# A change to a kernel

A Trainium2 kernel in raw Bass. Each change is traced through the code before it is run; then its result is given, and at the end why.

## The inputs

From the reference program:

~~~python
D_MODEL = 1024
BATCH = 1
SEQ = 256
DEPTH = 1
A_HEADS = 8
A_HEAD_DIM = 64
A_WIDTH = A_HEADS * A_HEAD_DIM
MOBA_BLOCK = 256
MOBA_TOPK = 3
MOBA_QCHUNK = 128
M_HEADS = 4
M_HEAD_DIM = 128
M_WIDTH = M_HEADS * M_HEAD_DIM
M_CONV = 4
M_CHUNK = 64
N_EXPERTS = 32
TOP_K = 4
D_FF = 1024
SWIGLU_LIMIT = 7.0
SWIGLU_ALPHA = 1.702
MOE_BLOCK = 256
ROPE_THETA = 10000.0
EPS = 1e-6
NEG = -1e30
IN_SIZES = (A_WIDTH, A_WIDTH, A_WIDTH, M_WIDTH, M_WIDTH, M_WIDTH, M_WIDTH, M_HEADS, M_HEADS, D_MODEL, D_MODEL)
IN_SPLITS = tuple(sum(IN_SIZES[:i + 1]) for i in range(len(IN_SIZES) - 1))
IN_COLS = sum(IN_SIZES)
kernel_name = 'hybrid_moba_mlstm_moe_block'
_drawn_inputs = setup_inputs
def setup_inputs(seed: int = 0) -> dict:
    key = jax.random.key(seed)
    ks = jax.random.split(key, 18)
    f32 = jnp.float32
    L = DEPTH
    def nrm(k, shape, scale):
        return jax.random.normal(k, shape, f32) * scale
    return {
        'x': nrm(ks[0], (BATCH, SEQ, D_MODEL), 1.0),
        'norm_mix_w': 1.0 + nrm(ks[1], (L, D_MODEL), 0.02),
        'w_in': nrm(ks[2], (L, D_MODEL, IN_COLS), D_MODEL ** -0.5),
        'm_conv_w': nrm(ks[3], (L, M_CONV, 2 * M_WIDTH), M_CONV ** -0.5),
        'm_conv_b': nrm(ks[4], (L, 2 * M_WIDTH), 0.01),
        'm_gate_bias': jnp.concatenate([nrm(ks[5], (L, M_HEADS), 0.1),
                                        3.0 + 3.0 * jax.random.uniform(ks[6], (L, M_HEADS), f32)], axis=-1),
        'm_head_norm_w': 1.0 + nrm(ks[7], (L, M_WIDTH), 0.02),
        'w_branch': nrm(ks[8], (L, A_WIDTH + M_WIDTH, D_MODEL), A_WIDTH ** -0.5),
        'w_out': nrm(ks[9], (L, D_MODEL, D_MODEL), D_MODEL ** -0.5),
        'norm_ffn_w': 1.0 + nrm(ks[10], (L, D_MODEL), 0.02),
        'w_router': nrm(ks[11], (L, D_MODEL, N_EXPERTS), D_MODEL ** -0.5),
        'b_router': nrm(ks[12], (L, N_EXPERTS), 0.01),
        'w_mlp1': nrm(ks[13], (L, N_EXPERTS, D_MODEL, 2 * D_FF), D_MODEL ** -0.5),
        'b_mlp1': nrm(ks[14], (L, N_EXPERTS, 2 * D_FF), 0.01),
        'w_mlp2': nrm(ks[15], (L, N_EXPERTS, D_FF, D_MODEL), D_FF ** -0.5),
        'b_mlp2': nrm(ks[16], (L, N_EXPERTS, D_MODEL), 0.01),
        'norm_final_w': 1.0 + nrm(ks[17], (D_MODEL,), 0.02),
    }
def setup_inputs(seed=0):
    import zlib
    import numpy as np
    out = dict(_drawn_inputs(seed))
    spreads = {}
    factors = {'m_conv_b': 3.531,
     'm_head_norm_w': 2.82,
     'b_mlp1': 8.0,
     'b_mlp2': 8.0,
     'norm_final_w': 2.869}
    for name, (base, spread) in spreads.items():
        noise = np.random.default_rng([zlib.crc32(name.encode()), seed]).standard_normal(out[name].shape)
        drawn = base * np.exp(spread * noise) if base else spread * noise
        out[name] = __import__('jax').numpy.asarray(drawn.astype(out[name].dtype))
    for name, factor in factors.items():
        out[name] = (out[name] * factor).astype(out[name].dtype)
    return out
~~~

## The kernel

This version passes the check below. Parts that the changes do not touch are left out, as marked.

~~~python
from contextlib import ExitStack
import numpy as np
import concourse.bass as bass
from concourse import mybir
F32 = mybir.dt.float32
F32R = mybir.dt.float32r
BF16 = mybir.dt.bfloat16
I32 = mybir.dt.int32
ALU = mybir.AluOpType
ACT = mybir.ActivationFunctionType
AX = mybir.AxisListType.X
P = 128
S = 256
TT = S // P
D = 1024
KB = D // P
AH, ADH = 8, 64
MH, MDH = 4, 128
AW = AH * ADH
MW = MH * MDH
CONV = 4
# ... lines 22 to 30 left out
EPS = 1e-6
NEG = -1e30
N = 512
O_MI = 3 * AW + 4 * MW
O_G = O_MI + 2 * MH
SLICES = ["mq", "mk", "mv", "aq", "ak", "av", "mo", "ga0", "ga1", "gm0", "gm1"]
# ... lines 37 to 43 stand in the diff
Q_OUT = Q_BRANCH + 4
Q_MOE = Q_OUT + 4
ITEMS = E + S * TOPK // C
PER_EXPERT = 12
assert RING == PER_EXPERT
MIX_RING = 7
HI_RING = 4
# ... lines 51 to 53 left out
assert SLOTS[Q_BRANCH:Q_MOE] == list(range(8)) and MIX_RING + 1 + Q_BRANCH % HI_RING == 10
ROWS = 4
# ... lines 56 to 101 left out
def slot_of(q):
    return SLOTS[q]
def build(nc, x, norm_mix_w, w_in, m_conv_w, m_conv_b, m_gate_bias, m_head_norm_w, w_branch, w_out,
          norm_ffn_w, w_router, b_router, w_mlp1, b_mlp1, w_mlp2, b_mlp2, norm_final_w, table, out):
    with ExitStack() as ctx:
        def sb(name, shape, dt=F32):
            return ctx.enter_context(nc.sbuf_tensor(name, shape, dt))
        def sem(name):
            return ctx.enter_context(nc.semaphore(name))
# ... lines 111 to 118 left out
        xs = sb("xs", [P, TT, D])
        xn = sb("xn", [P, TT, D])
        rows = sb("rows", [60, P])
        cols = sb("cols", [P, 60])
        gbias = sb("gbias", [MH, 2])
        wr = sb("wr", [P, KB, E])
        brt = sb("brt", [P, E])
        st = sb("st", [P, 16])
# ... lines 127 to 140 left out
        xhi = nc.alloc_sbuf_tensor_at("xhi", [P, KB, S], F32R, offset=xhi_at)
        xlo = nc.alloc_sbuf_tensor_at("xlo", [P, KB, S], F32R, offset=base + 4 * SLOT * MIX_RING)
# ... lines 143 to 163 left out
        hm = sb("hm", [P, TT, MH, MDH])
# ... lines 165 to 206 left out
        y_hi = nc.alloc_sbuf_tensor_at("moe_y_hi", [P, N], F32R, offset=y_at)
        y_lo = nc.alloc_sbuf_tensor_at("moe_y_lo", [P, N], F32R, offset=y_at + 4 * N)
# ... lines 209 to 212 left out
        mlo = merged_tile("merged_lo", ((xhi_at + 4 * 8 * P, xhi_at + 4 * 12 * P), (y_at + 4 * N, pre_at + 4 * 4 * P)))
# ... lines 214 to 216 left out
        b2t = sb("b2t", [P, N])
        slot_gate = st[:, 12:13]
        b1raw = xn[0:PIECES * E, :, :].rearrange("p t n -> p (t n)")
        moe = xn[:, :, :].rearrange("p t n -> p (t n)")
        xgT = moe[:, 0:N].rearrange("p (j g s) -> p j g s", j=4, g=2)
        xg = moe[:, N:2 * N]
        lin = moe[:, 2 * N:3 * N]
        sig = moe[:, 3 * N:4 * N]
        actv = sig
        actT = smo[:, 1, :].rearrange("p (j c) -> p j c", j=4)
        oneh = hm[:, :, 0, 0:C]
        gated = hm[:, :, 1, :]
# ... lines 229 to 235 stand in the diff
        once_landed = sem("place_used_once_landed")
        piece_landed = {i: landed[(i - 2) % 8] for i in range(CHUNKS)}
        half_landed = {3: landed[4], 5: landed[5]}
        slots_used = sem("slots_used")
        hi_ready, hi_used, lo_ready = sem("w_hi_ready"), sem("w_hi_used"), sem("w_lo_ready")
# ... lines 241 to 244 left out
        xh_even, xh_odd, xlow = sem("x_hi_even"), sem("x_hi_odd"), sem("x_lo")
        sumsq, meansq, root, rstd = sem("sumsq"), sem("meansq"), sem("root"), sem("rstd")
        xn_ready = sem("xn_ready")
        rows_turned, cols_ready = sem("rows_turned"), sem("cols_ready")
        xT_turned, xT_even, xT_odd = sem("xT_turned"), sem("xT_even"), sem("xT_odd")
        early_step = sem("vector_engine_early_steps")
# ... lines 251 to 285 left out
        out_sem = sem("out_stored")
        ident = cst[:, K_ID:K_ID + P]
        ones = cst[:, K_ONES:K_ONES + P]
        def wcol(i):
            return cols[:, i:i + 1]
# ... lines 291 to 296 stand in the diff
            return xlo_as_raw[:, :] if slot_of(u) == MIX_RING else rlo[:, slot_of(u), :]
        def hi_flat(u):
            if u >= Q_OUT:
                return ohi[u - Q_OUT][:, :, :].rearrange("p b n -> p (b n)")
            return whi[:, u % HI_RING].rearrange("p k n -> p (k n)")
        def by_k(flat):
            return flat.rearrange("p (k n) -> p k n", n=N)
        w_in2, w_branch2, w_out2 = w_in[0], w_branch[0], w_out[0]
        block = ctx.enter_context(nc.Block())
# ... lines 306 to 312 stand in the diff
                    sp.dma_start(cst[:, K_ID + P:K_END], table[:, K_ID + P:K_END]).then_inc(s_cst, 16)
                if u == 5:
                    sp.dma_start(wr[:, :, :], w_router[0].rearrange("(k p) n -> p k n", p=P)).then_inc(s_wr, 16)
                    sp.dma_start(brt[:, :], b_router[0:1, :].broadcast_to([P, E])).then_inc(s_wr, 16)
                if u == MIX_RING:
                    sp.dma_start(wfc[:, :, :], norm_ffn_w[0].rearrange("(g q j) -> q g j", g=2, j=ROWS)).then_inc(s_wfc, 16)
                if u >= MIX_RING:
# ... lines 320 to 326 stand in the diff
            for j in range(4):
                n, br = j // 2, 1 - j % 2
                sp.wait_ge(slots_used, Q_BRANCH + j - MIX_RING + 1)
                src = w_branch2[br * 4 * P:(br + 1) * 4 * P, n * N:(n + 1) * N].rearrange("(k p) n -> p k n", p=P)
                sp.dma_start(raw(Q_BRANCH + j), src).then_inc(landed[slot_of(Q_BRANCH + j)], 16)
            for j in range(4):
                n, half = j // 2, j % 2
                if j < 3:
                    sp.wait_ge(slots_used, Q_OUT + j - MIX_RING + 1)
                else:
                    sp.wait_ge(hi_used, Q_BRANCH)
                src = w_out2[half * 4 * P:(half + 1) * 4 * P, n * N:(n + 1) * N].rearrange("(k p) n -> p k n", p=P)
                sp.dma_start(raw(Q_OUT + j), src).then_inc(landed[slot_of(Q_OUT + j)], 16)
            def load(e, i, place, pieces=1):
                if i < 4:
                    g, half = i // 2, i % 2
                    src = w_mlp1[0, e, g * N:(g + 1) * N, :].rearrange("(p s) n -> p (s n)", s=ROWS)
                    src = src[:, half * 2 * SLOT:(half + 1) * 2 * SLOT]
                else:
                    src = w_mlp2[0, e].rearrange("(p s) n -> p (s n)", s=2 * ROWS)[:, (i - 4) * 2 * SLOT:(i - 3) * 2 * SLOT]
# ... lines 347 to 352 left out
                elif pieces == 2:
                    at = [0, SLOT, SLOT + FF, 2 * SLOT] if i in half_landed else [0, SLOT, 2 * SLOT]
                    for a, b, done in zip(at, at[1:], (place_landed[place], piece_landed[i], half_landed.get(i))):
                        sp.dma_start(places[place].rearrange("p a n -> p (a n)")[:, a:b], src[:, a:b]).then_inc(done, 16)
                elif place is None:
                    sp.dma_start(once[:, :, :].rearrange("p a n -> p (a n)"), src).then_inc(once_landed, 16)
                else:
                    sp.dma_start(places[place].rearrange("p a n -> p (a n)"), src).then_inc(place_landed[place], 16)
            def wait_freed(after, i):
                sp.wait_ge(slots_used, after * PER_EXPERT + (Q_MOE - PER_EXPERT + 2 * i + 2))
            def load_quad(e, g, place):
                if g < 2:
                    src = w_mlp1[0, e, g * N:(g + 1) * N, :].rearrange("(p s) n -> p (s n)", s=ROWS)
                else:
                    src = w_mlp2[0, e].rearrange("(p s) n -> p (s n)", s=2 * ROWS)
                sp.dma_start(quads[place].rearrange("p a n -> p (a n)"), src).then_inc(place_landed[place], 16)
            sp.wait_ge(p_turned, AH)
            load(0, 0, 0)
            def load_half(e, i, place, k):
                if i < 4:
                    src = w_mlp1[0, e, i // 2 * N:(i // 2 + 1) * N, :].rearrange("(p s) n -> p (s n)", s=ROWS)
                    at = (i % 2 * 2 + k) * SLOT
                else:
                    src, at = w_mlp2[0, e].rearrange("(p s) n -> p (s n)", s=2 * ROWS), ((i - 4) * 2 + k) * SLOT
                sp.dma_start(places[place][:, k, :], src[:, at:at + SLOT]).then_inc(place_landed[place], 16)
            sp.wait_ge(slots_used, Q_BRANCH + 1)
            load_half(0, 1, 1, 0)
            load_half(0, 4, 4, 0)
            sp.wait_ge(slots_used, Q_BRANCH + 2)
            load_half(0, 1, 1, 1)
            load_half(0, 4, 4, 1)
            sp.wait_ge(slots_used, Q_BRANCH + 3)
            load_half(0, 2, 2, 0)
            load_half(0, 3, 3, 0)
            sp.wait_ge(slots_used, Q_OUT)
# ... lines 388 to 419 left out
            for e in range((EXTRA_LAST + CHUNKS - 1) // CHUNKS):
                after = sp.value_load(first_item[0:1, e + 1:e + 2], min_val=1, max_val=ITEMS - 1)
                for i in range(CHUNKS):
# ... lines 423 to 426 left out
                    if m // CHUNKS not in QUADS:
                        if m in HALVED:
                            for k in range(2):
                                sp.wait_ge(slots_used, after * PER_EXPERT + (Q_MOE - PER_EXPERT + k + 1))
# ... lines 431 to 445 left out
            for t in range(TT):
                for n in range(2):
                    sp.wait_ge(normed, 2 * t + n + 1)
                    cut = slice(n * N, (n + 1) * N)
                    sp.dma_start(out[0, t * P:(t + 1) * P, cut], xn[:, t, cut]).then_inc(out_sem, 16)
            sp.wait_ge(out_sem, 16 * 2 * TT)
        @block.gpsimd
        def _(pool):
# ... lines 454 to 459 left out
            pool.wait_ge(slots_used, Q_MOE)
            pool.memset(y_hi[:, :].bitcast(F32), 0.0).then_inc(yw_zero, 1)
            pool.memset(y_lo[:, :].bitcast(F32), 0.0).then_inc(yw_zero, 1)
        @block.scalar
        def _(act):
            act.dma_start(rows[0:8, :], norm_mix_w[0].rearrange("(a b) -> a b", b=P)).then_inc(s_rows, 16)
            act.dma_start(rows[8:16, :], norm_ffn_w[0].rearrange("(a b) -> a b", b=P)).then_inc(s_rows, 16)
# ... lines 467 to 480 stand in the diff
                for j in range(2):
                    src = B[2 * (n % 2) + j][:, :]
                    dst = outs(j)
                    if len(dst.shape) == 3:
                        src = src.rearrange("p (a b) -> p a b", a=dst.shape[1])
                    nc.scalar.activation(dst, src, func).then_inc(taken[name], 1)
            def split(*units):
                for u in units:
# ... lines 489 to 510 stand in the diff
            split(2, 3)
            act.wait_ge(s_cst, 16)
            nc.scalar.activation(sel2[:, :], cst[0:64, K_SEL:K_SEL + MH * P], ACT.Copy).then_inc(sel_ready, 1)
            split(4)
            act.wait_ge(grow, 4)
            nc.scalar.activation(gr[:, 3, :], gr[:, 2, :], ACT.Exp, scale=-1.0).then_inc(gexp, 1)
# ... lines 517 to 519 left out
            def first_tap(g):
                act.wait_ge(taken["mk" if g else "mq"], 2)
                act.wait_ge(pads, 3)
                for b in range(MH * g, MH * (g + 1)):
                    nc.scalar.activation(mqk[:, b, :], pre[:, b, CONV - 1:CONV - 1 + S], ACT.Identity,
                                         scale=wcol(CONV_W + 2 * MH * (CONV - 1) + b), bias=wcol(CONV_B + b))\
                      .then_inc(tap, 1)
            first_tap(0)
            split(5)
            take("mk", lambda j: pre[:, MH + 2 * j:MH + 2 * j + 2, 3:3 + S])
            first_tap(1)
            split(6)
# ... lines 532 to 539 left out
            for g in range(2):
                act.dma_start(b2t[g * C:g * C + E, :], b_mlp2[0, :, g * N:(g + 1) * N]).then_inc(b2_in, 16)
# ... lines 542 to 546 left out
            for h in range(MH):
                off = B[4 + h // 2][:, (h % 2) * S + P:(h % 2) * S + 2 * P]
                for b, (src, s0) in enumerate(((dg[:, 2 * h, :], 0), (off, 0), (dg[:, 2 * h + 1, :], 1))):
                    nc.scalar.activation(wm[:, h, b, :], src, ACT.Exp, bias=gcol[:, 0, s0, h:h + 1]).then_inc(wexp, 1)
# ... lines 551 to 554 left out
            nc.scalar.activation(hs[:, 2, :, :], hs[:, 1, :, :], ACT.Sqrt).then_inc(hroot, 1)
# ... lines 556 to 562 left out
            def softmax(h):
# ... lines 564 to 566 left out
                for t in range(TT):
                    lo, hi = (0, P) if t == 0 else (P, 3 * P)
                    nc.scalar.activation(ps[:, h % 4, lo:hi], B[4 + h % 4][:, lo:hi], ACT.Exp,
                                         bias=am[:, h, 1, t:t + 1], scale=ADH ** -0.5,
                                         accum_out=am[:, h, 2, t:t + 1]).then_inc(probs, 1)
            def take_pT(h):
# ... lines 573 to 575 left out
                nc.scalar.activation(pt[:, h % 4, :], B[4 + h % 4][:, 0:3 * P], ACT.Copy).then_inc(pT_ready, 1)
# ... lines 577 to 588 left out
            for part in range(PIECES):
                act.dma_start(b1raw[part * E:(part + 1) * E, :], b_mlp1[0]).then_inc(b1_in, 16)
            act.dma_start(wfin[:, :], norm_final_w.rearrange("(a d) -> a d", a=1).broadcast_to([P, D])).then_inc(s_small2, 16)
            split(22)
            take("gm0", lambda j: sgm[:, j, 0:N], ACT.Sigmoid)
            for h in range(4, AH):
                take_pT(h)
            split(23, 24, 25)
            take("gm1", lambda j: sgm[:, j, N:D], ACT.Sigmoid)
            act.wait_ge(mbc, MH + 1)
            split(26)
            act.wait_ge(apv, 4)
            split(27, 28, 29)
            def b1_piece(part, ready):
                act.wait_ge(b1_step, ready)
                rows_of = slice(0, (PIECES, 2, 1)[part] * E)
                nc.scalar.activation(b1p[rows_of, :], b1raw[rows_of, :], ACT.Copy).then_inc(b1_ready, 1)
            def merged_hi(t, n):
                act.wait_ge(mg_turned, 2 * n + t + 1)
                nc.scalar.activation(mhi[t][n][:, :, :], B[4 + 2 * t + n][:, :].rearrange("p (k s) -> p k s", k=4),
                                     ACT.Copy).then_inc(mgT_ready, 1)
            def square(t, n):
                act.wait_ge(resid, 2 * n + t + 1)
# ... lines 612 to 618 stand in the diff
                act.wait_ge(sumsq, TT + TT + t + 1)
                act.wait_ge(meansq, TT + t + 1)
                nc.scalar.activation(st[:, 4 + t:5 + t], st[:, 9 + 2 * t:10 + 2 * t], ACT.Sqrt, scale=1.0 / D,
                                     bias=st[:, 2 + t:3 + t]).then_inc(root, 1)
            merged_hi(0, 0)
# ... lines 624 to 628 left out
            preload(ACT.Sqrt)
            act.wait_ge(slots_used, Q_OUT)
            square(0, 0)
            b1_piece(2, 3)
            act.wait_ge(sumsq, TT + 1)
# ... lines 634 to 637 left out
            act.wait_ge(sumsq, TT + 2)
# ... lines 639 to 645 left out
            for t in range(TT):
                nc.scalar.activation(lg[:, t, 2, :], lg[:, t, 0, :], ACT.Exp, bias=mx8[:, t, 8:9]).then_inc(rexp, 1)
            def take_xg(ready):
                act.wait_ge(gath, ready)
                nc.scalar.activation(xg.rearrange("p (s q) -> p s q", s=ROWS),
                                     B[6][:, :].rearrange("p (q s) -> p s q", s=ROWS), ACT.Copy).then_inc(xg_out, 1)
            take_xg(1)
            for t in range(TT):
                for g in range(2):
                    nc.scalar.activation(B[2 * t + g][:, :], xs[:, t, g * N:(g + 1) * N], ACT.Copy).then_inc(opened, 1)
# ... lines 656 to 658 left out
            with act.Fori(0, items) as i:
                act.wait_ge(glu_done, i + 1)
                nc.scalar.activation(sig, B[4][:, :], ACT.Sigmoid, scale=ALPHA).then_inc(sig_ready, 1)
# ... lines 662 to 666 left out
                act.wait_ge(slots_used, i * PER_EXPERT + (Q_MOE + PER_EXPERT))
                nc.scalar.activation(y_hi[:, :], B[7][:, :], ACT.Copy, scale=slot_gate[:, 0:1]).then_inc(yh_ready, 1)
            preload(ACT.Sqrt)
            def square_sum(t, n):
                act.wait_ge(last_scat, t + 1)
                nc.scalar.activation(xn[:, t, n * N:(n + 1) * N], B[2 * t + n][:, :], ACT.Square,
                                     accum_out=st[:, 8 + 2 * t + n:9 + 2 * t + n]).then_inc(sumsq, 1)
            def final_root(t):
                act.wait_ge(meansq, 2 * TT + t + 1)
                nc.scalar.activation(st[:, 4 + t:5 + t], st[:, 9 + 2 * t:10 + 2 * t], ACT.Sqrt, scale=1.0 / D,
                                     bias=st[:, 2 + t:3 + t]).then_inc(root, 1)
            square_sum(0, 0)
            square_sum(0, 1)
            act.wait_ge(sumsq, 3 * TT + 2)
# ... lines 681 to 684 left out
        @block.tensor
        def _(pe):
            mm = nc.tensor.matmul
            tables = cst[:, K_LOWER:K_LOWER + S]
            def keep_warm(n, table, idle=B[7][:, 0:S]):
# ... lines 690 to 723 stand in the diff
                            if n < 2:
                                for f in range(2):
                                    for k in range(HALF):
                                        last = mm(bank[:, f * S:(f + 1) * S],
                                                  w[:, k, (2 * j + f) * P:(2 * j + f + 1) * P],
                                                  x[:, (u % 2) * HALF + k, :], start=(first and f == 0 and k == 0),
                                                  stop=(end and k == HALF - 1), skip_group_check=True)
                            else:
                                for k in range(HALF):
                                    last = mm(bank[:, :], x[:, (u % 2) * HALF + k, j * P:(j + 1) * P],
                                              w[:, k, :], start=(first and k == 0),
                                              stop=(end and k == HALF - 1))
                        if part == 1:
                            last.then_inc(hi_used, 1)
                    last.then_inc(slots_used, 1)
# ... lines 739 to 748 stand in the diff
            pe.wait_ge(gate_lo, 1)
            for part, x in enumerate((xhi, xlo)):
                for k in range(KB):
                    last = mm(B[4][:, 0:S], wg[:, k, :], x[:, k, :], start=(part == 0 and k == 0),
                              stop=(part == 1 and k == KB - 1))
# ... lines 754 to 757 left out
            for h in range(MH):
                mm(B[4 + h // 2][:, (h % 2) * S:(h % 2 + 1) * S], sel2[:, P * h:P * (h + 1)], m2[:, :],
                   start=True, stop=True).then_inc(mbc, 1)
            for g, row in enumerate((5, 7)):
# ... lines 762 to 778 left out
            for h in range(MH):
# ... lines 780 to 783 left out
                mm(o[:, S:S + MDH + 1], wm[:, h, 2, :], vaug[:, 1, h, :], start=False, stop=True).then_inc(mpv, 1)
# ... lines 785 to 854 left out
            for c in range(2 * TT):
# ... lines 856 to 862 left out
                by_part = ((1, 0), (1, 1), (0, 0), (0, 1), (0, 2), (1, 2))
                by_branch = ((1, 0), (1, 1), (1, 2), (0, 0), (0, 1), (0, 2))
                for step, (br, part) in enumerate(by_branch if t else by_part):
                    u = Q_BRANCH + 2 * n + 1 - br
                    if c == 3 and step == 3:
# ... lines 868 to 876 stand in the diff
                        y = ylo[br][:, b, :] if part == 1 else yhi[:, 4 * br + b, :]
                        w = by_k(lo_flat(u) if part == 2 else hi_flat(u))
                        last = mm(B[2 - 2 * (c % 2) + br][:, :], y[:, t * P:(t + 1) * P], w[:, b, :],
                                  start=(part == 0 and b == 0), stop=(part == 2 and b == 3))
                    if t and part == 2:
                        last.then_inc(slots_used, 1)
                if t == 0:
                    last.then_inc(branched, 1)
            def logits_by_expert(t, half):
                bank = B[4 + 2 * t]
                for k in range(4 * half, 4 * half + 4):
                    last = mm(bank[(k % 4) * E:(k % 4 + 1) * E, 0:P], wr[:, k, :], xnT[:, k, t * P:(t + 1) * P],
                              start=(half == 0), stop=(half == 1), skip_group_check=True)
                if half:
                    last.then_inc(logits_done, 1)
            def logits_by_token(t):
                pe.wait_ge(lgT_ready, t + 1)
                mm(B[5][:, t * E:(t + 1) * E], lgT[:, t * P:(t + 1) * P], cst[:, K_FOLD:K_FOLD + E], start=True, stop=True)\
                    .then_inc(logits_done, 1)
            for c in range(2 * TT):
# ... lines 897 to 900 left out
                halves = (range(0, 4), range(4, KB))
                steps = [(part, half) for half in halves for part in range(3)] if t else [(part, range(KB)) for part in range(3)]
                for part, ks in steps:
                    if part == 1 and c < TT:
                        pe.wait_ge(mlo_ready, 3 + t)
                    if part == 2 and c == 0:
                        turn_merged(1, 1)
                    if part == 2 and c == 3 and ks[0] == 0:
                        turn_x(0, 1)
                    for k in ks:
                        u = Q_OUT + 2 * n + k // 4
                        if part == 0 and c < TT:
                            if k == 0:
                                pe.wait_ge(mgT_ready, 1 + t)
                            if k == 4:
# ... lines 916 to 924 stand in the diff
                                  start=(part == 0 and k == 0), stop=(part == 2 and k == KB - 1))
                    if t and part == 2:
                        last.then_inc(slots_used, 1)
                if t == 0:
                    last.then_inc(mixed, 1)
# ... lines 930 to 940 left out
            keep_warm(2, tables, idle)
# ... lines 942 to 944 left out
            mm(B[6][:, 0:E], lower, sel[0], start=True, stop=True).then_inc(ranked, 1)
            mm(B[7][:, 0:E], ones, sel[0], start=True, stop=False)
            pe.wait_ge(chosen, 2)
            mm(B[7][:, 0:E], lower, sel[1], start=False, stop=True).then_inc(ranked, 1)
            mm(B[4][0:1, 0:E], ones[:, 0:1], sel[0], start=True, stop=False)
            mm(B[4][0:1, 0:E], ones[:, 0:1], sel[1], start=False, stop=True).then_inc(ranked, 1)
            def gather(ready):
                for t in range(TT):
                    pe.wait_ge(onehot, ready - 1 + t)
# ... lines 954 to 957 left out
            def turn_router_gates(ready):
                pe.wait_ge(gated_ready, ready)
# ... lines 960 to 962 left out
            def turn_gates(ready):
                pe.wait_ge(gated_ready, ready)
# ... lines 965 to 968 left out
            def turn_rows(ready):
                pe.wait_ge(xg_out, ready)
# ... lines 971 to 1024 left out
            def item(i, held, in_pieces={}, in_halves={}):
                pe.wait_ge(row_ready, i + 1)
                for u in range(2):
                    for g in range(2):
                        last = mm(B[4 + u][g * C:(g + 1) * C, :], row_of[:, :],
                                  by_group(b1p[:, u * FF:(u + 1) * FF], g), start=True, stop=False,
                                  skip_group_check=True)
# ... lines 1032 to 1058 left out
                mlp1(KB - 1, 0).then_inc(glu_done, 1)
# ... lines 1060 to 1064 left out
                mlp1(KB - 1, 1).then_inc(slots_used, 2)
# ... lines 1066 to 1077 left out
                for h in range(2):
# ... lines 1079 to 1090 left out
                    last.then_inc(slots_used, 2)
# ... lines 1092 to 1115 left out
            pe.wait_ge(yl_ready, items + 1)
            pe.sem_inc(last_rows, 1)
            pe.wait_ge(last_rows, 2)
            scatter(y_lo, last_scat)
        @block.vector
# ... lines 1121 to 1146 stand in the diff
                    if k == 0:
# ... lines 1148 to 1157 stand in the diff
             .then_inc(gate_lo, 1)
            lows(2)
            dve.wait_ge(gates_done, 1)
            for row, at in ((1, 32), (2, 96), (3, 64)):
                v.tensor_copy(gr[:, row, :], B[4][at:at + MH, 0:S]).then_inc(early_step, 1)
            dve.wait_ge(s_small, 16 * 2)
            dve.wait_ge(early_step, EARLY + 3)
            v.scalar_tensor_tensor(out=gr[:, 0, :], in0=B[4][0:MH, 0:S], scalar=gbias[:, 0:1], in1=gr[:, 3, :],
                                   op0=ALU.add, op1=ALU.add).then_inc(grow, 1)
            v.scalar_tensor_tensor(out=gr[:, 1, :], in0=gr[:, 1, :], scalar=gbias[:, 1:2], in1=gr[:, 2, :],
                                   op0=ALU.add, op1=ALU.add).then_inc(grow, 1)
# ... lines 1169 to 1172 left out
            lows(3)
            dve.wait_ge(gexp, 1)
            v.tensor_scalar(gr[:, 3, :], gr[:, 3, :], 1.0, None, ALU.add).then_inc(grow, 1)
            dve.wait_ge(gexp, 2)
            v.scalar_tensor_tensor(out=gr[:, 4, :], in0=gr[:, 1, :], scalar=0.0, in1=gr[:, 3, :],
                                   op0=ALU.min, op1=ALU.subtract).then_inc(grow, 1)
            dve.wait_ge(grow, 6)
            v.tensor_tensor_scan(gr[:, 2, :], gr[:, 4, :], gr[:, 4, :], 0.0, ALU.add, ALU.bypass).then_inc(grow, 1)
            dve.wait_ge(grow, 7)
            v.tensor_tensor(gr[:, 5, :], gr[:, 0, :], gr[:, 2, :], ALU.subtract).then_inc(grow, 1)
# ... lines 1183 to 1186 left out
            v.scalar_tensor_tensor(out=gr[:, 7, :], in0=gr[:, 2, :], scalar=-1.0, in1=gr[:, 4, :],
                                   op0=ALU.mult, op1=ALU.subtract).then_inc(grow, 1)
            dve.wait_ge(grow, 10)
            v.scalar_tensor_tensor(out=m2[32:32 + MH, :], in0=gr[:, 4, :], scalar=-1.0, in1=m2[0:MH, :].bitcast(F32),
                                   op0=ALU.mult, op1=ALU.subtract).then_inc(grow, 1)
            lows(4)
            def convolve(g):
                dve.wait_ge(tap, MH * (g + 1))
                for j in range(CONV - 2, -1, -1):
                    for b in range(MH * g, MH * (g + 1)):
# ... lines 1197 to 1199 left out
                        v.scalar_tensor_tensor(out=mqk[:, b, :], in0=pre[:, b, j:j + S], scalar=w,
                                               in1=mqk[:, b, :], op0=ALU.mult, op1=ALU.add).then_inc(conv, 1)
# ... lines 1202 to 1206 left out
            def rotate(g):
                name = "ak" if g else "aq"
                n = SLICES.index(name)
                dve.wait_ge(slots_used, 2 * n + 2)
                for t in range(TT):
                    src = B[2 * (n % 2) + t][:, :].rearrange("p (h d) -> p h d", h=AH)
# ... lines 1213 to 1217 left out
                    v.tensor_tensor(a, src, cos, ALU.mult).then_inc(rope_step, 1)
                    v.tensor_tensor(b[:, :, 32:64], src[:, :, 0:32], sin, ALU.mult).then_inc(rope_step, 1)
# ... lines 1220 to 1238 left out
            for b in range(2):
                dst = dg[:, 4 * b:4 * b + 4, :]
                src = B[4 + b][:, :].rearrange("p (a s) -> p a s", a=4)
# ... lines 1242 to 1312 left out
            def take_yaT(j):
                dve.wait_ge(apv, j + 1)
                src = B[4 + 2 * (j % 2)][:, 0:S]
# ... lines 1316 to 1326 left out
            for b in range(MH):
                dve.wait_ge(ym_turned, MH // 2)
                src = B[4 + b // 2 * 2 + 1][:, (b % 2) * S:(b % 2 + 1) * S]
# ... lines 1330 to 1352 left out
            for c in range(2 * TT):
# ... lines 1354 to 1362 left out
                v.tensor_tensor(mg[:, t, cut], sga[:, t, cut], sgm[:, t, cut], ALU.add).then_inc(merged, 1)
                if c == 0:
                    lows(26, 27)
                if c == 1:
                    dve.wait_ge(b1_in, 16 * PIECES)
                    v.tensor_scalar(b1raw[:, FF:2 * FF], b1raw[:, FF:2 * FF], 1.0, None, ALU.add).then_inc(b1_step, 1)
# ... lines 1369 to 1373 left out
            def b1_rest(part):
                dve.wait_ge(b1_ready, part + 1)
                rows_of = slice(0, (2 - part) * E)
                v.tensor_tensor(b1raw[rows_of, :], b1raw[rows_of, :], b1p[rows_of, :], ALU.subtract).then_inc(b1_step, 1)
# ... lines 1378 to 1381 left out
            def ffn_norm(t):
                dve.wait_ge(root, TT + t + 1)
                v.reciprocal(st[:, 6 + t:7 + t], st[:, 4 + t:5 + t]).then_inc(rstd, 1)
# ... lines 1385 to 1387 left out
            def scale_logits(t):
                dve.wait_ge(s_wr, 16 * 2)
                dve.wait_ge(rstd, TT + t + 1)
                dve.wait_ge(logits_done, 2 * t + 2)
                v.scalar_tensor_tensor(out=lg[:, t, 0, :], in0=B[5][:, t * E:(t + 1) * E], scalar=st[:, 6 + t:7 + t],
                                       in1=brt[:, :], op0=ALU.mult, op1=ALU.add).then_inc(router_step, 1)
# ... lines 1394 to 1403 left out
            for c in range(2 * TT):
                t, n = c % 2, c // 2
                cut = slice(n * N, (n + 1) * N)
                if t == 0:
                    dve.wait_ge(mixed, n + 1)
                else:
                    dve.wait_ge(slots_used, Q_OUT + 2 * (n + 1))
                v.tensor_tensor(xs[:, t, cut], B[(c + 2) % 4][:, :], xs[:, t, cut], ALU.add).then_inc(resid, 1)
                if c == 0:
                    b1_rest(1)
                    lows(29)
                if c == 1:
                    v.memset(gated, 0.0).then_inc(gated_zero, 1)
                    v.memset(ohT[:, :, :].bitcast(F32), 0.0).then_inc(gated_zero, 1)
                    v.tensor_copy(turner[:, 0:P], ident).then_inc(gated_zero, 1)
                if n == 0:
                    dve.wait_ge(sumsq, TT + c + 1)
# ... lines 1421 to 1427 stand in the diff
            ffn_norm(1)
            take_logits(1)
            choose(0)
            scale_logits(1)
            choose(1)
# ... lines 1433 to 1437 left out
            def one_hots(places, at):
                for t in range(TT):
                    v.tensor_scalar(oneh[:, t, :], places, at[t], st[:, 6 + t:7 + t], ALU.is_equal, ALU.mult).then_inc(onehot, 1)
            def take_xgT(ready):
                dve.wait_ge(xg_turned, ready)
# ... lines 1443 to 1445 left out
            for t in range(TT):
                dve.wait_ge(chosen, t + 1)
                dve.wait_ge(ranked, t + 1)
                v.scalar_tensor_tensor(out=pos[:, t, 0:E], in0=B[6 + t][:, 0:E], scalar=1.0,
                                       in1=lg[:, t, 1, :], op0=ALU.add, op1=ALU.mult).then_inc(pos_ready, 1)
# ... lines 1451 to 1456 left out
            v.tensor_scalar(cnt[:, 0, :], B[4][0:1, 0:E], C + 0.5, 1.0, ALU.is_gt, ALU.add).then_inc(count_step, 1)
# ... lines 1458 to 1461 left out
            v.tensor_tensor(cnt[:, 0, :], cnt[:, 0, :], cnt[:, 1, :], ALU.add).then_inc(count_step, 1)
            dve.wait_ge(count_step, 5)
            v.tensor_tensor(cnt[:, 0, :], cnt[:, 0, :], cnt[:, 2, :], ALU.add).then_inc(count_step, 1)
            dve.wait_ge(count_step, 6)
            v.tensor_tensor_scan(cnt[:, 3, :], cnt[:, 0, :], cnt[:, 0, :], 0.0, ALU.add, ALU.bypass).then_inc(count_step, 1)
# ... lines 1467 to 1471 left out
            v.tensor_reduce(mx8[:, :, 9:10].rearrange("p t a -> p (t a)"), lg[:, :, 4, :], AX, ALU.add).then_inc(router, 1)
            dve.wait_ge(router, 2)
            v.reciprocal(mx8[:, :, 10:11], mx8[:, :, 9:10]).then_inc(router, 1)
# ... lines 1475 to 1596 left out
~~~

## The check

Each version is built for the chip and then run in the instruction-level simulator with its race detector on. The run must end, and the outputs must be finite and agree with the reference within bounds. A version can fail by a data race, a semaphore race, a deadlock, NaN or inf, wrong values, a read of memory that it has not written, or a refusal by the build. The simulator fills memory that was never written with NaN and refuses most reads of bytes that still belong to an earlier tile.

## Change 1, to the kernel above

~~~diff
--- before.py
+++ after.py
@@ -37,7 +37,7 @@
 COL = {"aq": 0, "ak": AW, "av": 2 * AW, "mq": 3 * AW, "mk": 3 * AW + MW, "mv": 3 * AW + 2 * MW,
        "mo": 3 * AW + 3 * MW, "ga0": O_G, "ga1": O_G + N, "gm0": O_G + 2 * N, "gm1": O_G + 3 * N}
 SLOT = 2 * FF
-EARLY = 1
+EARLY = 4
 RING = 12
 HALF = SLOT // N
 Q_BRANCH = 2 * len(SLICES)
@@ -229,7 +229,8 @@
         gatedT = smo[:, 0, 0:S]
         B = [ctx.enter_context(nc.psum_tensor(f"bank{i}", [P, N], F32)) for i in range(8)]
         s_wfc, wr_ready = sem("norm_ffn_w_in"), sem("router_w_scaled")
-        s_x, s_cst, s_rows = sem("x_in"), sem("constants_in"), sem("rows_in")
+        s_x, s_x1, s_cst, s_rows = sem("x_first_tile_in"), sem("x_second_tile_in"), sem("constants_in"), sem("rows_in")
+        first_landed = sem("first_unit_half_landed")
         s_small, s_small2, s_wr = sem("small_in"), sem("late_small_in"), sem("router_in")
         landed = [sem(f"slot{i}_landed") for i in range(MIX_RING + 1)]
         place_landed = [sem(f"place{i}_landed") for i in range(PLACES)]
@@ -291,6 +292,10 @@
         NORM_MIX, NORM_FFN, CONV_W, CONV_B, HEAD_W = 0, 8, 16, 48, 56
         def loads_before(q):
             return SLOTS[:q].count(SLOTS[q])
+        def ready(u):
+            return u + HALF
+        def xT_bank(k):
+            return B[2] if k == 1 else B[4 + k // 2]
         def raw(u):
             return ring[:, slot_of(u), :].rearrange("p (k n) -> p k n", n=N)
         def lo_flat(u):
@@ -306,7 +311,7 @@
         @block.sync
         def _(sp):
             for t in range(TT):
-                sp.dma_start(xs[:, t, :], x[0, t * P:(t + 1) * P, :]).then_inc(s_x, 16)
+                sp.dma_start(xs[:, t, :], x[0, t * P:(t + 1) * P, :]).then_inc((s_x, s_x1)[t], 16)
             sp.dma_start(cst[:, K_ID:K_ID + P], table[:, K_ID:K_ID + P]).then_inc(s_ident, 16)
             for u in range(Q_BRANCH):
                 if u == 3:
@@ -320,7 +325,11 @@
                     sp.wait_ge(slots_used, u - MIX_RING + 1)
                 c, k0 = COL[SLICES[u // 2]], (u % 2) * HALF * P
                 src = w_in2[k0:k0 + HALF * P, c:c + N].rearrange("(k p) n -> p k n", p=P)
-                sp.dma_start(raw(u), src).then_inc(landed[slot_of(u)], 16)
+                if u == 0:
+                    sp.dma_start(raw(u)[:, 0:2, :], src[:, 0:2, :]).then_inc(first_landed, 16)
+                    sp.dma_start(raw(u)[:, 2:4, :], src[:, 2:4, :]).then_inc(landed[slot_of(u)], 16)
+                else:
+                    sp.dma_start(raw(u), src).then_inc(landed[slot_of(u)], 16)
                 if u == 1:
                     sp.dma_start(wgate[:, :, :], w_in2[:, O_MI:O_MI + 2 * MH].rearrange("(k p) n -> p k n", p=P))\
                       .then_inc(s_gate, 16)
@@ -467,14 +476,8 @@
             act.dma_start(rows[16:48, :], m_conv_w[0].rearrange("j (a b) -> (j a) b", b=P)).then_inc(s_rows, 16)
             act.dma_start(rows[48:56, :], m_conv_b[0].rearrange("(a b) -> a b", b=P)).then_inc(s_rows, 16)
             act.dma_start(rows[56:60, :], m_head_norm_w[0].rearrange("(a b) -> a b", b=P)).then_inc(s_rows, 16)
-            for g in range(2):
-                act.dma_start(gbias[:, g:g + 1], m_gate_bias[0, g * MH:(g + 1) * MH].rearrange("(h a) -> h a", a=1))\
-                   .then_inc(s_small, 16)
             def preload(func):
                 nc.scalar.activation(warm[:, 0:1], warm[:, 1:2], func)
-            def norm_root():
-                act.wait_ge(meansq, TT)
-                nc.scalar.activation(st[:, 4:4 + TT], st[:, 2:2 + TT], ACT.Sqrt).then_inc(root, TT)
             def take(name, outs, func=ACT.Copy):
                 n = SLICES.index(name)
                 act.wait_ge(slots_used, 2 * n + 2)
@@ -489,22 +492,36 @@
                     act.wait_ge(landed[slot_of(u)], 16 * (loads_before(u) + 1))
                     if HI_RING <= u < Q_OUT:
                         act.wait_ge(hi_used, u - HI_RING + 1)
-                        act.wait_ge(lo_ready, u - HI_RING + 1)
+                        act.wait_ge(lo_ready, ready(u - HI_RING))
                     nc.scalar.activation(hi_flat(u), ring[:, slot_of(u), :], ACT.Copy).then_inc(hi_ready, 1)
             act.wait_ge(pads, 3)
             preload(ACT.Sqrt)
-            act.wait_ge(s_x, 16 * TT)
-            nc.scalar.activation(xn[:, 1, :], xs[:, 1, :], ACT.Square, accum_out=st[:, 1:2]).then_inc(sumsq, 1)
-            norm_root()
-            act.wait_ge(rstd, TT)
-            nc.scalar.activation(xn[:, 1, :], xs[:, 1, :], ACT.Copy, scale=st[:, 7:8]).then_inc(xn_ready, 1)
-            split(0)
+            act.wait_ge(meansq, 1)
+            nc.scalar.activation(st[:, 4:5], st[:, 2:3], ACT.Sqrt).then_inc(root, 1)
+            act.wait_ge(s_x1, 16)
+            nc.scalar.activation(xn[:, 1, N:D], xs[:, 1, N:D], ACT.Square, accum_out=st[:, 9:10]).then_inc(sumsq, 1)
+            act.wait_ge(meansq, TT)
+            act.wait_ge(sumsq, TT)
+            nc.scalar.activation(st[:, 5:6], st[:, 9:10], ACT.Sqrt, scale=1.0 / D, bias=st[:, 3:4]).then_inc(root, 1)
+            for t in range(TT):
+                act.wait_ge(rstd, t + 1)
+                nc.scalar.activation(xn[:, t, N:D], xs[:, t, N:D], ACT.Copy, scale=st[:, 6 + t:7 + t]).then_inc(xn_ready, 1)
+            for k in range(HALF):
+                if k == 0:
+                    act.wait_ge(first_landed, 16)
+                if k == 2:
+                    act.wait_ge(landed[slot_of(0)], 16)
+                nc.scalar.activation(by_k(hi_flat(0))[:, k, :], raw(0)[:, k, :], ACT.Copy)\
+                  .then_inc(hi_ready, 1)
             act.wait_ge(cols_ready, 1)
             for k in range(4, 8):
-                act.wait_ge(xT_turned, k // 2 + 1)
-                nc.scalar.activation(xhi[:, k, :], B[4 + k // 2][:, (k % 2) * S:(k % 2 + 1) * S], ACT.Copy,
+                act.wait_ge(xT_turned, k // 2 * 2 + 2)
+                nc.scalar.activation(xhi[:, k, :], xT_bank(k)[:, (k % 2) * S:(k % 2 + 1) * S], ACT.Copy,
                                      scale=wcol(NORM_MIX + k)).then_inc(xh_odd, 1)
             split(1)
+            for g in range(2):
+                act.dma_start(gbias[:, g:g + 1], m_gate_bias[0, g * MH:(g + 1) * MH].rearrange("(h a) -> h a", a=1))\
+                   .then_inc(s_small, 16)
             act.wait_ge(s_gate, 16)
             act.wait_ge(gate_pad, 2)
             nc.scalar.activation(wgh, wgate[:, :, :].rearrange("p k (g m) -> p k g m", g=2), ACT.Copy).then_inc(gate_hi, 1)
@@ -612,7 +629,7 @@
                 nc.scalar.activation(squares, xs[:, t, n * N:(n + 1) * N], ACT.Square,
                                      accum_out=st[:, 8 + 2 * t + n:9 + 2 * t + n]).then_inc(sumsq, 1)
             def take_xT(t, n):
-                act.wait_ge(xT_turned, 4 + 2 * n + t + 1)
+                act.wait_ge(xT_turned, KB + 2 * n + t + 1)
                 nc.scalar.activation(xnT[:, 4 * n:4 * n + 4, t * P:(t + 1) * P],
                                      B[4 + 2 * t + n][:, :].rearrange("p (k s) -> p k s", k=4), ACT.Copy).then_inc(xT_odd, 1)
             def ffn_root(t):
@@ -690,34 +707,53 @@
                 for _ in range(n):
                     mm(idle, table[:, 0:P], table[:, 0:S], start=True, stop=True)
             def turn():
-                pe.wait_ge(xn_ready, TT)
                 for k in range(KB):
                     for t in range(TT):
-                        last = nc.tensor.transpose(B[4 + k // 2][:, (k % 2) * S + t * P:(k % 2) * S + (t + 1) * P],
+                        if k in (0, 4):
+                            pe.wait_ge(*((xn_ready, t + 1) if k else (early_step, t + 3)))
+                        last = nc.tensor.transpose(xT_bank(k)[:, (k % 2) * S + t * P:(k % 2) * S + (t + 1) * P],
                                                    xn[:, t, k * P:(k + 1) * P], ident)
-                    if k % 2:
-                        last.then_inc(xT_turned, 1)
+                    last.then_inc(xT_turned, 1)
             def turn_x(t, n):
                 pe.wait_ge(resid, 2 * n + t + 1)
                 for k in range(4 * n, 4 * n + 4):
                     last = nc.tensor.transpose(B[4 + 2 * t + n][:, (k % 4) * P:(k % 4 + 1) * P],
                                                xs[:, t, k * P:(k + 1) * P], ident)
                 last.then_inc(xT_turned, 1)
+            def first_unit(w_hi, w_lo):
+                for part, (w, x) in enumerate(((w_hi, xhi), (w_hi, xlo), (w_lo, xhi))):
+                    for k in range(HALF):
+                        if part == 0:
+                            pe.wait_ge(xh_even, k + 1)
+                            pe.wait_ge(hi_ready, k + 1)
+                        if part == 1:
+                            pe.wait_ge(xlow, k + 1)
+                        if part == 2:
+                            pe.wait_ge(lo_ready, k + 1)
+                        for b in range(4):
+                            last = mm(B[b // 2][:, (b % 2) * S:(b % 2 + 1) * S], w[:, k, b * P:(b + 1) * P], x[:, k, :],
+                                      start=(part == 0 and k == 0 and b % 2 == 0), stop=False, skip_group_check=True)
+                    if part == 1:
+                        last.then_inc(hi_used, 1)
+                last.then_inc(slots_used, 1)
             def project(n, between=None):
                 if n >= 2:
                     pe.wait_ge(taken[SLICES[n - 2]], 2)
                 for u in (2 * n, 2 * n + 1):
                     w_hi, w_lo = by_k(hi_flat(u)), by_k(lo_flat(u))
+                    if u == 0:
+                        first_unit(w_hi, w_lo)
+                        continue
                     for part, (w, x) in enumerate(((w_hi, xhi), (w_hi, xlo), (w_lo, xhi))):
                         if part == 0:
-                            pe.wait_ge(hi_ready, u + 1)
+                            pe.wait_ge(hi_ready, ready(u))
                         if part == 2:
-                            pe.wait_ge(lo_ready, u + 1)
+                            pe.wait_ge(lo_ready, ready(u))
                         if u < 2:
                             if part == 1:
                                 pe.wait_ge(xlow, 4 * (u + 1))
                             else:
-                                pe.wait_ge(xh_odd if u else xh_even, 4)
+                                pe.wait_ge(xh_odd, 4)
                         for j in range(2):
                             bank = B[2 * (n % 2) + j]
                             first, end = part == 0 and u % 2 == 0, part == 2 and u % 2 == 1
@@ -739,10 +775,11 @@
                     if between and u % 2 == 0:
                         between()
             pe.wait_ge(early_step, 1)
-            keep_warm(12, hm[:, :, :, :].rearrange("p t h d -> p (t h d)"))
+            keep_warm(8, hm[:, :, :, :].rearrange("p t h d -> p (t h d)"))
             pe.wait_ge(s_ident, 16)
             pe.wait_ge(s_rows, 16 * 5)
             nc.tensor.transpose(B[0][:, 0:60], rows[:, :], ident[0:60, 0:60]).then_inc(rows_turned, 1)
+            keep_warm(2, hm[:, :, :, :].rearrange("p t h d -> p (t h d)"))
             turn()
             pe.wait_ge(cols_ready, 1)
             project(0)
@@ -868,9 +905,9 @@
                         turn_merged(0, 1)
                     if t == 0:
                         if part == 0:
-                            pe.wait_ge(hi_ready, u + 1)
+                            pe.wait_ge(hi_ready, ready(u))
                         if part == 2:
-                            pe.wait_ge(lo_ready, u + 1)
+                            pe.wait_ge(lo_ready, ready(u))
                     if c == 0 and part == 0 and br == 0:
                         pe.wait_ge(yaT_ready, 4)
                     for b in range(4):
@@ -916,9 +953,9 @@
                                 pe.wait_ge(mgT_ready, 3 + t)
                         if t == 0 and k % 4 == 0:
                             if part == 0:
-                                pe.wait_ge(hi_ready, u + 1)
+                                pe.wait_ge(hi_ready, ready(u))
                             if part == 2:
-                                pe.wait_ge(lo_ready, u + 1)
+                                pe.wait_ge(lo_ready, ready(u))
                         y = (mlo if part == 1 else mhi)[t][k // 4]
                         w = by_k(lo_flat(u) if part == 2 else hi_flat(u))
                         last = mm(B[(c + 2) % 4][:, :], y[:, k % 4, :], w[:, k % 4, :],
@@ -1121,26 +1158,32 @@
         def _(dve):
             v = nc.vector
             v.memset(hm[:, 0, 0:2, :], 0.0).then_inc(early_step, 1)
-            dve.wait_ge(s_x, 16 * TT)
+            dve.wait_ge(s_x, 16)
             v.tensor_tensor_reduce(xn[:, 0, :], xs[:, 0, :], xs[:, 0, :], 1.0, 0.0, ALU.mult, ALU.add,
                                    st[:, 0:1]).then_inc(sumsq, 1)
-            dve.wait_ge(sumsq, TT)
-            v.tensor_scalar(st[:, 2:2 + TT], st[:, 0:TT], 1.0 / D, EPS, ALU.mult, ALU.add).then_inc(meansq, TT)
-            dve.wait_ge(root, TT)
-            v.reciprocal(st[:, 6:6 + TT], st[:, 4:4 + TT]).then_inc(rstd, TT)
-            dve.wait_ge(rstd, TT)
-            v.tensor_scalar(xn[:, 0, :], xs[:, 0, :], st[:, 6:7], None, ALU.mult).then_inc(xn_ready, 1)
+            dve.wait_ge(sumsq, 1)
+            v.tensor_scalar(st[:, 2:3], st[:, 0:1], 1.0 / D, EPS, ALU.mult, ALU.add).then_inc(meansq, 1)
+            dve.wait_ge(s_x1, 16)
+            v.tensor_tensor_reduce(xn[:, 1, 0:N], xs[:, 1, 0:N], xs[:, 1, 0:N], 1.0, 0.0, ALU.mult, ALU.add,
+                                   st[:, 1:2]).then_inc(early_step, 1)
+            dve.wait_ge(early_step, 2)
+            v.tensor_scalar(st[:, 3:4], st[:, 1:2], 1.0 / D, EPS, ALU.mult, ALU.add).then_inc(meansq, 1)
+            for t in range(TT):
+                dve.wait_ge(root, t + 1)
+                v.reciprocal(st[:, 6 + t:7 + t], st[:, 4 + t:5 + t]).then_inc(rstd, 1)
+                dve.wait_ge(rstd, t + 1)
+                v.tensor_scalar(xn[:, t, 0:N], xs[:, t, 0:N], st[:, 6 + t:7 + t], None, ALU.mult).then_inc(early_step, 1)
             dve.wait_ge(rows_turned, 1)
             v.tensor_copy(cols[:, :], B[0][:, 0:60]).then_inc(cols_ready, 1)
             dve.wait_ge(cols_ready, 1)
             def lows(*units):
                 for u in units:
-                    dve.wait_ge(hi_ready, u + 1)
+                    dve.wait_ge(hi_ready, ready(u))
                     v.tensor_tensor(lo_flat(u), ring[:, slot_of(u), :], hi_flat(u).bitcast(F32), ALU.subtract)\
                      .then_inc(lo_ready, 1)
             for k in range(4):
-                dve.wait_ge(xT_turned, k // 2 + 1)
-                src = B[4 + k // 2][:, (k % 2) * S:(k % 2 + 1) * S]
+                dve.wait_ge(xT_turned, k + 1 if k < 2 else 4)
+                src = xT_bank(k)[:, (k % 2) * S:(k % 2 + 1) * S]
                 v.tensor_scalar(xhi[:, k, :], src, wcol(NORM_MIX + k), None, ALU.mult).then_inc(xh_even, 1)
             for half in range(2):
                 for k in range(4 * half, 4 * half + 4):
@@ -1148,10 +1191,16 @@
                         dve.wait_ge(xh_even, 4)
                     if k == 4:
                         dve.wait_ge(xh_odd, 4)
-                    src = B[4 + k // 2][:, (k % 2) * S:(k % 2 + 1) * S]
+                    src = xT_bank(k)[:, (k % 2) * S:(k % 2 + 1) * S]
                     v.scalar_tensor_tensor(out=xlo[:, k, :], in0=src, scalar=wcol(NORM_MIX + k),
                                            in1=xhi[:, k, :].bitcast(F32), op0=ALU.mult, op1=ALU.subtract).then_inc(xlow, 1)
-                lows(half)
+                if half:
+                    lows(1)
+                    continue
+                for k in range(HALF):
+                    dve.wait_ge(hi_ready, k + 1)
+                    v.tensor_tensor(by_k(lo_flat(0))[:, k, :], raw(0)[:, k, :], by_k(hi_flat(0))[:, k, :].bitcast(F32),
+                                    ALU.subtract).then_inc(lo_ready, 1)
             dve.wait_ge(gate_hi, 1)
             dve.wait_ge(gate_pad, 2)
             v.tensor_tensor(wgl, wgate[:, :, :].rearrange("p k (g m) -> p k g m", g=2), wgh.bitcast(F32), ALU.subtract)\
@@ -1421,7 +1470,7 @@
                     v.tensor_scalar(st[:, 2 + t:3 + t], st[:, 8 + 2 * t:9 + 2 * t], 1.0 / D, EPS, ALU.mult, ALU.add)\
                      .then_inc(meansq, 1)
             take_logits(0)
-            dve.wait_ge(xT_turned, 8)
+            dve.wait_ge(xT_turned, KB + 4)
             v.tensor_copy(xnT[:, 4:8, P:2 * P], B[7][:, :].rearrange("p (k s) -> p k s", k=4)).then_inc(xT_even, 1)
             ffn_norm(0)
             scale_logits(0)
~~~

### Trace

1. Hunks in order.
   - `EARLY` goes from 1 to 4.
   - `s_x` splits into `s_x`/`s_x1`, and `first_landed` is new.
   - `ready(u)=u+HALF` and `xT_bank(k)` are new (k=1 in B[2], else B[4+k//2]).
   - SP: x tiles use separate semaphores, and unit 0 loads in two halves.
   - ACT: gbias DMAs move after `split(1)`; the norm is per tile, with columns N:D on ACT; unit 0 is split in four chunks; `xT_turned` waits change.
   - `take_xT` waits from base KB.
   - PE: `turn` increments per k; `first_unit` writes B[0] and B[1]; `ready` replaces u+1; warm-up is 8+2.
   - DVE: norm halves, `lows` with `ready`, unit 0 low chunks, and a final `xT_turned` wait of KB+4.

2. `early_step` count. The DVE increments are memset 1, the half-tile reduce 2, and `xn[:, t, 0:N]` scaling 3 (t=0) and 4 (t=1). That equals EARLY=4. The three `gr` copies make 7, and `dve.wait_ge(early_step, EARLY + 3)` asks for 7. PE asks t+3, that is 3 and 4. All shown increments come from Vector in queue order, so the constant closes.

3. Could `dve.wait_ge(sumsq, 1)` be met by ACT's Square instead of Vector's reduce? ACT runs `act.wait_ge(meansq, 1)` before that Square, and `meansq` reaches 1 only by the instruction behind the DVE wait. So Vector always gives the first increment and ACT the second. `act.wait_ge(sumsq, TT)` then covers ACT's own `st[:, 9:10]`. The total stays 2, which later waits such as `TT + TT + t + 1` expect. No semaphore race.

4. Norm data.
   - Tile 0: `st[:,0:1]` is waited for by sumsq 1; `st[:,2:3]` by meansq 1; root in `st[:,4:5]` by root 1; reciprocal in `st[:,6:7]` by rstd 1 on both engines.
   - Tile 1: Vector sums columns 0:512 into `st[:,1:2]`, waited by `early_step` 2, then `st[:,3:4]` = sum/D+EPS. ACT computes sqrt(`st9`/D + `st3`) after meansq 2 and sumsq 2. That is the whole row's mean square with EPS once.
   - Totals of `meansq`, `root`, `rstd` and `xn_ready` are 2 each, as before the change.

   The Trainium skill's Vector page warns that a same-engine read-after-write of a [P,1] statistic needs a semaphore; each one here has it.

5. Overlapping `xn` writes. Vector's reduce writes junk to all of `xn[:,0,:]`; ACT writes `xn[:,0,N:D]` only after rstd 1, which follows sumsq 1 through meansq and root. Tile 1's junk is divided at N, Vector left and ACT right, and each engine waits on its own junk writer (`early_step` 2, `sumsq` 2) before overwriting. ACT never waits on `s_x` itself, but reading `xs[:,0,N:D]` follows meansq 1, hence Vector's wait on s_x. `xs[:,1]` has `s_x1` on both engines. Closed.

6. `turn` runs. k=0,t=0 waits early_step 3; t=1 waits 4; k=1..3 stay in columns below 512. k=4 waits xn_ready 1 then 2, covering columns 512 to 1023. `xT_turned` becomes 1..8. Vector waits 1, 2, 4, 4; ACT waits 6, 6, 8, 8.

7. Does a bank collide? Vector reads B[4] at count 1 while PE writes k=1 into B[2]; it reads B[2] at 2 while PE writes B[5]; it reads B[5] at 4 while PE writes B[6]. ACT reads B[6] at 6 while PE writes B[7], then B[7] at 8. Vector's read of B[6], B[7] follows `xh_odd` 4. The move of k=1 to B[2] is what keeps the early read of B[4] clear of a PE write.

8. Is B[2] still being read when unit 2 clears it? Unit 2 comes after `first_unit`, whose part 1 waits xlow 2 at k=1; that is Vector's last read of B[2]. B[4] for the gates follows the DVE increment `gate_lo`, later in Vector's queue than all xlo reads. The two added warm matmuls write B[7] before `turn`, on the same engine, with operands `hm` columns 0:256, exactly the memset range (2 × 128). B[0]'s 60 columns are read before `cols_ready`, which PE waits for ahead of `project(0)`.

9. Unit 0 chunks. HALF = 2048/512 = 4. ACT increments `hi_ready` 1..4, k 0,1 after `first_landed` 16 and k 2,3 after `landed` 16, matching `[:, 0:2, :]` and `[:, 2:4, :]`. Vector chunk k waits hi_ready k+1, so its `raw(0)` read follows the landing. `lo_ready` also gets 4. Unit 1 then gives 5 = ready(1); unit 29 gives 33 = ready(29). ACT's unit 4 asks hi_used 1 and lo_ready 4. `landed[slot_of(0)]` still counts 16 per unit, so reuse counts hold.

10. `first_unit` accumulation. b=0 and b=2 start B[0] and B[1] at part 0, k=0; b=1 and b=3 do not. By the Trainium skill's PSUM page, first_mm clears the bank's bits and a following matmul without it overwrites clear columns, so columns 256:512 begin fresh. Later parts add. Unit 1 has `first` False (u%2=1), adds x blocks 4..7 and ends the groups. Output column block b matches 2j+f. The terms are hi·xhi, hi·xlo and lo·xhi, as in the general loop. `hi_used` and `slots_used` each get one. The `continue` skips `between`, which `project(0)` does not pass.

11. Deadlock. Vector reaches `rows_turned` after its norm work; PE transposes rows before waiting early_step 3. ACT splits unit 0 before `cols_ready`; Vector makes xh_even without ACT's odd blocks; xlow half 0 precedes low chunks, and xh_odd 4 needs only turn and columns. gbias DMAs are issued by ACT before `gate_hi`, and Vector waits s_small after gates_done. No cycle.

12. Later counts. `take_xT` gives 8+1 for (0,0); the DVE wait of 12 is the fourth turn_x. Branch and output waits use `ready`. Left-out lines naming `s_x`, `xT_turned` or `hi_ready` cannot be checked.

13. Operands. The f32r outputs go through activation or Vector casts as before, GpSimd gains nothing, and two semaphores are added.

14. Weighing: no printed line gives a fault. The riskiest new access is B[2] holding the k=1 transpose ahead of projection 1, closed by `pe.wait_ge(xlow, k + 1)` in `first_unit`. The forecast is a pass, with the residual risk in unprinted waits.

Verdict before the run: it passes the check (chance of passing: 88 in 100).

### Result

The version passed the check. It also gave the right result on a Trainium2 chip.

## Why change 1 passed

A near version failed with a data race:

~~~text
PsumBankConflict: PSUM bank conflict (core 0): DVE READ(bank4) and the earlier PE WRITE(bank4) both use PSUM bank 4, partitions 0-31, and nothing orders them: the earlier instruction is PE instruction #15 and engine DVE is only synchronized with PE instructions through #13.
Prior Instruction I-1136 :  PE Matmult out=[dt.float32@bank4_set+384:[[512, 128], [1, 128]]] in=[dt.float32@cst_set:[[1666, 128], [1, 128]], dt.float32@xn_set+1152:[[2048, 128], [1, 128]]] start_tensor_calc=True stop_tensor_calc=True is_transpose=True tile_size=(128, 128) tile_position=(0, 0)  update:S[xT_turned]++1
[cut]
~~~

From that version to this one:

~~~diff
--- before.py
+++ after.py
@@ -295,4 +295,6 @@
         def ready(u):
             return u + HALF
+        def xT_bank(k):
+            return B[2] if k == 1 else B[4 + k // 2]
         def raw(u):
             return ring[:, slot_of(u), :].rearrange("p (k n) -> p k n", n=N)
@@ -514,6 +516,6 @@
             act.wait_ge(cols_ready, 1)
             for k in range(4, 8):
-                act.wait_ge(xT_turned, k + 1)
-                nc.scalar.activation(xhi[:, k, :], B[4 + k // 2][:, (k % 2) * S:(k % 2 + 1) * S], ACT.Copy,
+                act.wait_ge(xT_turned, k // 2 * 2 + 2)
+                nc.scalar.activation(xhi[:, k, :], xT_bank(k)[:, (k % 2) * S:(k % 2 + 1) * S], ACT.Copy,
                                      scale=wcol(NORM_MIX + k)).then_inc(xh_odd, 1)
             split(1)
@@ -710,5 +712,5 @@
                         if k in (0, 4):
                             pe.wait_ge(*((xn_ready, t + 1) if k else (early_step, t + 3)))
-                        last = nc.tensor.transpose(B[4 + k // 2][:, (k % 2) * S + t * P:(k % 2) * S + (t + 1) * P],
+                        last = nc.tensor.transpose(xT_bank(k)[:, (k % 2) * S + t * P:(k % 2) * S + (t + 1) * P],
                                                    xn[:, t, k * P:(k + 1) * P], ident)
                     last.then_inc(xT_turned, 1)
@@ -1181,6 +1183,6 @@
                      .then_inc(lo_ready, 1)
             for k in range(4):
-                dve.wait_ge(xT_turned, k + 1)
-                src = B[4 + k // 2][:, (k % 2) * S:(k % 2 + 1) * S]
+                dve.wait_ge(xT_turned, k + 1 if k < 2 else 4)
+                src = xT_bank(k)[:, (k % 2) * S:(k % 2 + 1) * S]
                 v.tensor_scalar(xhi[:, k, :], src, wcol(NORM_MIX + k), None, ALU.mult).then_inc(xh_even, 1)
             for half in range(2):
@@ -1190,5 +1192,5 @@
                     if k == 4:
                         dve.wait_ge(xh_odd, 4)
-                    src = B[4 + k // 2][:, (k % 2) * S:(k % 2 + 1) * S]
+                    src = xT_bank(k)[:, (k % 2) * S:(k % 2 + 1) * S]
                     v.scalar_tensor_tensor(out=xlo[:, k, :], in0=src, scalar=wcol(NORM_MIX + k),
                                            in1=xhi[:, k, :].bitcast(F32), op0=ALU.mult, op1=ALU.subtract).then_inc(xlow, 1)
~~~

The easiest place to break is the overlap of `turn` with Vector's first reads of its result. PE now increments `xT_turned` once per k, so Vector may read block 0 at count 1 while PE goes on transposing.

In the near version both blocks 0 and 1 lay in B[4]. Its message names the PE write at `bank4_set+384` from `xn_set+1152`: 384 = 256 + 128 and 1152 = 1024 + 128, so k=1, t=1. PE instruction #15 is two after #13, the last one Vector was ordered behind, which is k=0, t=1. The wait for `k + 1` = 1 ordered Vector behind block 0 only. Vector read columns 0 to 255 while PE could write 384 to 511 of the same bank.

The Trainium skill's PSUM page gives the rule: two engines on one bank and quadrant collide even at disjoint columns.

Here `return B[2] if k == 1 else B[4 + k // 2]` leaves block 0 alone in B[4] and block 1 alone in B[2]. The remaining banks hold two blocks and are read only when full: Vector waits for 4 on B[5], and ACT's `k // 2 * 2 + 2` gives 6 on B[6] and 8 on B[7]. The near version on a chip: not run.

The trace in hindsight. The forecast was right. Step 7 decided it: it walked the banks against the counts and said that moving k=1 to B[2] "is what keeps the early read of B[4] clear of a PE write", which the near version's message confirms. Step 8 closed the new cost of that move: `xlow` 2 puts Vector's last B[2] read before unit 2 writes there.



Step 12 rested on left-out lines: the calls of `take_xT` are not printed, nor any hidden use of `s_x`, `xT_turned` or `hi_ready`. The passing run settles for the simulator that no such line breaks this version.

To carry over. When a producer's semaphore is made finer, so that a reader may start after one block, check for each count which PSUM bank TensorE writes next. Disjoint columns of the bank and quadrant being read do not help: the block needs a bank or quadrant of its own, or the reader must wait until that bank is full, or TensorE must wait for the read before it writes there again.
